# A change to a kernel

A Trainium2 kernel in Tile. Each change is traced through the code before it is run; then its result is given, and at the end why.

## The inputs

From the reference program:

~~~python
D_MODEL = 1024
BATCH = 1
SEQ = 1024
DEPTH = 1
CHUNK = 64
Q_BLOCK = 128
A_QK_DIM = 64
A_V_DIM = 2 * A_QK_DIM
A_HEADS = D_MODEL // 256
A_WIDTH = A_HEADS * A_V_DIM
B_HEAD_DIM = 64
B_HEADS = D_MODEL // 128
B_WIDTH = B_HEADS * B_HEAD_DIM
B_KV_RANK = D_MODEL // 8
IDX_HEADS = 8
IDX_DIM = 64
TOPK_MAX = 256
N_ALIBI_HEADS = A_HEADS + B_HEADS
IN_SPLITS = (
    A_HEADS * 2 * A_QK_DIM,
    A_HEADS * 2 * A_QK_DIM,
    A_WIDTH,
    B_WIDTH,
    B_KV_RANK,
    IDX_HEADS * IDX_DIM,
    IDX_DIM,
    IDX_HEADS,
    2 * D_MODEL,
)
IN_COLS = sum(IN_SPLITS)
N_GROUPS = 4
EXPERTS_PER_GROUP = 4
N_EXPERTS = N_GROUPS * EXPERTS_PER_GROUP
TOP_K_IN_GROUP = 2
D_FF_EXPERT = D_MODEL // 4
LN_EPS = 1e-5
RMS_EPS = 1e-5
DEEPNORM_ALPHA = (2.0 * DEPTH) ** 0.25
DEEPNORM_BETA = (8.0 * DEPTH) ** -0.25
kernel_name = "hybrid_diffattn_dsa_hmoe_block"
~~~

The reference program's inputs, by name, type and shape:

~~~text
x: float32 [1, 1024, 1024]
c: float32 [1, 1024]
ada_w: float32 [1, 1024, 6144]
ada_b: float32 [1, 6144]
w_in: float32 [1, 1024, 4808]
lambda_q1: float32 [1, 64]
lambda_k1: float32 [1, 64]
lambda_q2: float32 [1, 64]
lambda_k2: float32 [1, 64]
a_subln_g: float32 [1, 128]
kv_norm_g: float32 [1, 128]
w_uk: float32 [1, 128, 8, 64]
w_uv: float32 [1, 128, 8, 64]
w_a_proj: float32 [1, 512, 1024]
w_b_proj: float32 [1, 512, 1024]
w_o: float32 [1, 1024, 1024]
ln1_g: float32 [1, 1024]
ln1_b: float32 [1, 1024]
w_group: float32 [1, 1024, 4]
b_group: float32 [1, 4]
w_expert_router: float32 [1, 1024, 16]
b_expert_router: float32 [1, 16]
w_exp_gate: float32 [1, 16, 1024, 256]
w_exp_up: float32 [1, 16, 1024, 256]
w_exp_down: float32 [1, 16, 256, 1024]
ln2_g: float32 [1, 1024]
ln2_b: float32 [1, 1024]
~~~

## The kernel

This version passes the check below. Parts that the changes do not touch are left out, as marked.

~~~python
import math
from contextlib import ExitStack
import numpy as np
import concourse.bass as bass
import concourse.tile as tile
from concourse import mybir
from concourse.bass import ds
from concourse._compat import with_exitstack
FT = mybir.dt.float32
FR = mybir.dt.float32r
BF = mybir.dt.bfloat16
I32 = mybir.dt.int32
# ... lines 13 to 16 left out
OP = mybir.AluOpType
AX = mybir.AxisListType
PSUM = bass.MemoryType.PSUM
DRAM = bass.MemoryType.DRAM
T = 1024
D = 1024
KC = 8
# ... lines 24 to 30 left out
SL_A = [float(SLOPES[i]) for i in (0, 3, 6, 9)]
# ... lines 32 to 37 left out
MPACK_N = [1920, 1920, 384]
SLOTS = {"L": 16, "wr": 2, "wh": 2, "wl": 2, "X": 14, "P": 6, "b": 2}
HALVES = {"pt": 4, "sg": 4}
def run(*gens):
    for g in gens:
        for _ in g:
            pass
def chain(*gens):
    for g in gens:
        yield from g
def weave(*gens):
    live = [[0.0, n, g] for n, g in enumerate(gens)]
    while live:
        x = min(live)
        try:
            x[0] += next(x[2])
        except StopIteration:
            live.remove(x)
@with_exitstack
def block_kernel(ctx: ExitStack, tc, a, out, dbg=None):
    nc = tc.nc
    V, S, G, PE = nc.vector, nc.scalar, nc.gpsimd, nc.tensor
    dma = nc.sync.dma_start
    ET = mybir.EngineType
    cp = ctx.enter_context(tc.tile_pool(name="consts", bufs=1))
    sb = ctx.enter_context(tc.tile_pool(name="sb", bufs=1))
    ps = ctx.enter_context(tc.tile_pool(name="ps", bufs=1, space=PSUM))
    dr = ctx.enter_context(tc.tile_pool(name="dr", bufs=1, space=DRAM))
    def mark(n):
        if dbg:
            dbg(n)
    def s4(name, tag, shape=(128, 1024), dt=FT):
        return sb.tile(list(shape), dt, name=name, tag=tag, bufs=SLOTS[tag])
    def s2(name, tag, shape=(128, 512), dt=FT):
        return sb.tile(list(shape), dt, name=name, tag=tag, bufs=HALVES[tag])
# ... lines 73 to 85 left out
    def tiny(name, w=8, dt=FT, bufs=8, tag=None):
        return sb.tile([128, w], dt, name=name, tag=f"tiny{w}{tag or ''}", bufs=bufs)
    BANKS = {"mm": 2, "lg": 3, "tp": 2, "av": 1}
    def bank(name, tag, shape=(128, 512)):
        return ps.tile(list(shape), FT, name=name, tag=tag, bufs=BANKS[tag])
    def sub(o, i0, i1, e=V):
        e.tensor_tensor(o, i0, i1, op=OP.subtract)
    def copy(o, i, e=None):
        if e is None:
            S.activation(o, i, AF.Copy)
        else:
            e.tensor_copy(o, i)
# ... lines 98 to 101 left out
    def mm3(o, wh, wl, xh, xl, first, last):
        PE.matmul(o, wl, xh, start=first, stop=False)
        PE.matmul(o, wh, xl, start=False, stop=False)
        PE.matmul(o, wh, xh, start=False, stop=last)
# ... lines 106 to 112 left out
    G.iota(jp, pattern=[[1, 128]], base=0, channel_multiplier=-1)
    ident = cp.tile([128, 128], FT, name="ident")
    V.tensor_scalar(ident, jp, 0.0, None, op0=OP.is_equal)
    ident_bf = cp.tile([128, 128], BF, name="ident_bf")
    V.tensor_scalar(ident_bf, jp, 0.0, None, op0=OP.is_equal)
    tri = cp.tile([128, 128], BF, name="tri")
    V.tensor_scalar(tri, jp, 0.0, None, op0=OP.is_gt)
# ... lines 120 to 125 left out
    G.iota(iota_r, pattern=[[1, 128]], base=0, channel_multiplier=0, allow_small_or_imprecise_dtypes=True)
    dist = cp.tile([128, 1024], U16, name="dist")
    uh, ul = [None] * KC, [None] * KC
    def wload(src, n=1024, split=G):
        raw = s4("wraw", "wr")
        dma(raw[:, :n], src)
        h, l = s4("wh", "wh", dt=FR), s4("wl", "wl", dt=FR)
        copy(h[:, :n], raw[:, :n])
        sub(l[:, :n], raw[:, :n], h[:, :n], split)
        return h, l
    def proj(ch, use, split=G, w=None):
        h, l = w or wload(a["w_main"][ch], split=split)
        for half in range(2):
# ... lines 139 to 145 left out
    def split_psum(p, scale=None, n=128):
        h, l = s2("hl", "sg", dt=FR), s2("hl", "sg", dt=FR)
        if scale is None:
            copy(h[:n], p[:n])
            sub(l[:n], p[:n], h[:n])
        else:
            S.activation(h, p, AF.Copy, scale=scale)
            V.scalar_tensor_tensor(l, p, scale, h, op0=OP.mult, op1=OP.subtract)
        return h, l
    def spill(st, half, h, l, n=128):
        t = slice(half * 512, half * 512 + 512)
        dma(st[0, :n, t], h[:n].bitcast(FT))
        dma(st[1, :n, t], l[:n].bitcast(FT))
    def stage(name, n=128):
        return dr.tile([2, n, 1024], FT, name=name, tag=f"st_{name}", bufs=4)
    def stack(dst, st, off, outer):
        G.dma_start(dst, bass.AP(tensor=st.tensor, offset=st.offset + off, ap=[[outer, 2], [1024, 64], [1, 1024]]))
    def stack_q(dst, st):
        for s in range(2):
            stack(dst[s], st, s * 64 * 1024, 128 * 1024)
    def stack_k(hh, ll, st):
        for s in range(2):
            stack(hh[s], st, s * 64 * 1024, 0)
            stack(ll[s], st, (128 + s * 64) * 1024, 0)
# ... lines 170 to 188 left out
    def start_chunk(n, ch):
        src = a["w_ikw"] if ch is None else a["w_main"][ch]
        raw = s4("wraw", "wr")
# ... lines 192 to 195 left out
        sub(l[:, :nn], raw[:, :nn], h[:, :nn], G)
# ... lines 197 to 199 left out
    for n in range(3):
        tag = ("lg", "lg", "mm")[n]
        banks.append([bank("ps0", tag), bank("ps0", tag if n != 1 else "av")])
    def u_chunk(j):
        w = [s4("adaw", "X") for _ in range(2)]
        for i in range(2):
            dma(w[i], a["ada_a"][j, :, i * 1024:i * 1024 + 1024])
        xt = s4("xt", "X")
        dma(xt, a["xT"][:, j, :])
        acc = s2("mod", "pt")[:, 0:256]
        for k in range(KC):
# ... lines 211 to 215 left out
        p = bank("pmod", "tp", (128, 2))
# ... lines 217 to 220 left out
        h, l = s4("uh", "L", dt=FR), s4("ul", "L", dt=FR)
        V.tensor_scalar(xt, xt, modc[:, j, 1:2], modc[:, j, 0:1], op0=OP.mult, op1=OP.add)
        copy(h, xt)
        sub(l, xt, h, G)
        uh[j], ul[j] = h, l
    def u_mm(j, n):
        h, l, m = W0[n]
        c = slice(j * m, j * m + m)
        for half in range(2):
            t = slice(half * 512, half * 512 + 512)
            mm3(banks[n][half][:m], h[:, c], l[:, c], uh[j][:, t], ul[j][:, t], j == 0, j == KC - 1)
# ... lines 232 to 241 left out
    for j in range(3, KC):
# ... lines 243 to 248 left out
    for n in range(3):
        u_mm(KC - 1, n)
    dtmp = s4("dtmp", "X")
    G.iota(dtmp, pattern=[[1, 1024]], base=-896, channel_multiplier=-1, allow_small_or_imprecise_dtypes=True)
    S.activation(dist, dtmp, AF.Abs)
    for half in range(2):
        use_ikw(half, banks[0][half])
    ik = [s4("ik", "X", dt=FR) for _ in range(2)]
    stack(ik[0], ikst, 0, 0)
    stack(ik[1], ikst, 64 * 1024, 0)
    def iq_stacks(c):
        iq[2 * c], iq[2 * c + 1] = s4("iq", "X", dt=FR), s4("iq", "X", dt=FR)
        stack_q(iq[2 * c:2 * c + 2], iqst[c])
    for n in (1, 2):
        for half in range(2):
            h, l = split_psum(banks[n][half])
            spill(iqst[n - 1], half, h, l)
        iq_stacks(n - 1)
    mark("projections of the index queries")
    run(proj_hl(CH_IQ + 2, iqst[2], then=lambda: iq_stacks(2)), proj_hl(CH_IQ + 3, iqst[3], then=lambda: iq_stacks(3)))
    iw = cp.tile([128, 8, 8], FT, name="iw")
    p = bank("piw", "tp", (128, 64))
# ... lines 271 to 273 left out
    sc = [s4(f"sc{i}", "P") for i in range(5)]
    def scv(qb):
        i, o = PACK[qb]
        return sc[i][:, o:o + (qb + 1) * 128]
    def scores():
        for qb in range(2, NB):
            L = (qb + 1) * 128
            for c0 in range(0, L, 512):
                n = min(512, L - c0)
                acc = scv(qb)[:, c0:c0 + n]
                for h in range(8):
                    p = bank("psc", "lg")
                    q = iq[h][:, qb * 128:qb * 128 + 128]
                    PE.matmul(p[:, :n], q, ik[1][:, c0:c0 + n], start=True, stop=False)
                    PE.matmul(p[:, :n], q, ik[0][:, c0:c0 + n], start=False, stop=True)
                    r = s2("relu", "pt")
                    S.activation(r[:, :n], p[:, :n], AF.Relu)
                    w = iw[:, qb, h:h + 1]
                    if h == 0:
# ... lines 293 to 299 stand in the diff
        mark("top-k")
        hl = [s4(f"hl{i}", "X", (128, 2, 1024), U16) for i in range(5)]
        def part(qb, w):
            i, o = PACK[qb]
            return hl[i][:, w, o:o + (qb + 1) * 128]
        for i in range(5):
            n = PACK_N[i]
            m = s4("key", "X", dt=I32)
            V.tensor_scalar(m[:, :n], sc[i][:, :n].bitcast(I32), 31, 0x7FFFFFFF, op0=OP.arith_shift_right, op1=OP.bitwise_and)
            V.tensor_tensor(m[:, :n], m[:, :n], sc[i][:, :n].bitcast(I32), op=OP.bitwise_xor)
            mv = m[:, :n].bitcast(U16).rearrange("p (n two) -> p two n", two=2)
            copy(hl[i][:, 0, :n].bitcast(I16), mv[:, 1].bitcast(I16), V)
            copy(hl[i][:, 1, :n], mv[:, 0], V)
            yield 2.9 * n / 1024
        junk = s4("junk", "b", (128, 2048), BF)
        ones_row = junk[:, 1024:2048]
        V.memset(ones_row, 1.0)
        yield from search([7, 3, 2], [6, 5, 4], part, junk, ones_row)
    def search(*args):
        *groups, part, junk, ones_row = args
        NQ = 3
        def tk(name, dt=FT):
            return tiny(name, 4, dt=dt, tag="k", bufs=24)
        def count(gr, w, thr, signed):
            dst = tk("cnt")
            for i, qb in enumerate(gr):
                x = part(qb, w)
                if signed:
                    x = x.bitcast(I16)
                V.tensor_scalar(junk[:, :(qb + 1) * 128], x, thr[:, i:i + 1], None, op0=OP.is_ge, op1=OP.add,
                                accum_out=dst[:, i:i + 1])
            return dst[:, :NQ]
        def keep(x, dt=FT):
            t = cp.tile([128, 4], dt, name=x)
            return t[:, :NQ]
        thr, vhi, need, need2, tval = {}, {}, {}, {}, {}
        for g, gr in enumerate(groups):
            thr[g] = tk("thr")
            V.memset(thr[g], 0.0)
        for b in range(15, -1, -1):
            for g, gr in enumerate(groups):
# ... lines 341 to 344 left out
                yield 1.9
        for g, gr in enumerate(groups):
# ... lines 347 to 352 left out
            for i, qb in enumerate(gr):
                V.scalar_tensor_tensor(part(qb, 1), part(qb, 0).bitcast(I16), vhi[g][:, i:i + 1], part(qb, 1),
                                       op0=OP.is_equal, op1=OP.mult)
            yield 4.5
            thr[g] = tk("thr")
            V.memset(thr[g], 32768.0)
        for b in range(15, -1, -1):
            for g, gr in enumerate(groups):
# ... lines 361 to 366 left out
                yield 2.0
        for g, gr in enumerate(groups):
# ... lines 369 to 373 left out
            sub(need2[g], need[g], cnt)
# ... lines 375 to 383 left out
            yield 2.5
        for g, gr in enumerate(groups):
            for i, qb in enumerate(gr):
                L = (qb + 1) * 128
                t = tval[g][:, i:i + 1]
                eq = s2("eq", "pt", (128, 1024), BF)
                V.tensor_scalar(eq[:, :L], scv(qb), t, None, op0=OP.is_equal)
                cs = s4("cs", "b")
                V.tensor_tensor_scan(cs[:, :L], ones_row[:, :L], eq[:, :L], 0.0, OP.mult, OP.add)
                e2 = s2("e2", "pt", (128, 1024), BF)
                V.scalar_tensor_tensor(e2[:, :L], cs[:, :L], need2[g][:, i:i + 1], eq[:, :L], op0=OP.is_le, op1=OP.mult)
                V.scalar_tensor_tensor(eq[:, :L], scv(qb), t, e2[:, :L], op0=OP.is_gt, op1=OP.add)
                V.tensor_scalar(e2[:, :L], eq[:, :L], -1.0, -BIG, op0=OP.add, op1=OP.mult)
# ... lines 397 to 403 stand in the diff
        for j in range(n):
            PE.matmul(p[:, j:j + 1], src_sq[:, j * 128:j * 128 + 128], one_f[:, 1:2], start=True, stop=True)
        copy(dst, p, V)
    def kv():
# ... lines 408 to 413 stand in the diff
            sq = s2("cksq", "sg")
            S.activation(sq, ck[:, t], AF.Square)
            rms_cols(sq, ms[:, half * 4:half * 4 + 4])
        yield from proj(CH_KV, use)
        V.tensor_scalar(ms, ms, EPS, None, op0=OP.add)
        S.activation(ms, ms, AF.Sqrt)
        V.reciprocal(ms, ms)
        for half in range(2):
            t = slice(half * 512, half * 512 + 512)
            p = bank("pbc", "tp")
            for j in range(4):
# ... lines 425 to 433 stand in the diff
        for g in range(4):
            acc = s4("macc", "b")
            for k in range(KC):
                w = s4("adaw", "X")
                dma(w, a["ada_b"][g, k])
                if k == 0:
                    V.tensor_scalar(acc, w, cond[:, 0:1], None, op0=OP.mult)
                else:
                    V.scalar_tensor_tensor(acc, w, cond[:, k:k + 1], acc, op0=OP.mult, op1=OP.add)
                yield 0.0
            for q in range(2):
                p = bank("pmr", "av")
                PE.matmul(p[0:1], one_f[:, 0:1], acc[:, q * 512:q * 512 + 512], start=True, stop=True)
                br = s2("br", "sg")
                o = g * 1024 + q * 512
                dma(br[0:1], a["ada_brow"][0:1, o:o + 512])
                V.tensor_tensor(br[0:1], p[0:1], br[0:1], op=OP.add)
                dma(mod_d[0:1, o:o + 512], br[0:1])
    gates_d = dr.tile([16, 128, 1024], FT, name="gates_d")
    def gates():
        mark("gates")
        mr = mod_rows()
        for g in range(16):
            def use_g(half, p, g=g):
# ... lines 458 to 471 stand in the diff
    lp = lamt[:, 256:384]
    lt = cp.tile([128, 8], FT, name="lt")
    V.tensor_tensor(lp, lamt[:, 0:128], lamt[:, 128:256], op=OP.mult)
    V.reduce_sum(lt[:, 0:2], lp.rearrange("p (a b) -> p a b", a=2), axis=AX.X)
    S.activation(lt[:, 2:4], lt[:, 0:2], AF.Exp)
    nlam = cp.tile([128, 1], FT, name="nlam")
# ... lines 478 to 484 stand in the diff
        G.memset(t[0:64, 960:1024], BIG)
        return t
    def softmax_rows(q, hh, ll, bias, L, sel=None):
        P = s4("P", "P")
        mx = tiny("mx")
        for n_, c0 in enumerate(range(0, L, 512)):
            n = min(512, L - c0)
            p = bank("plg", "lg")
            PE.matmul(p[:, :n], q, ll[:, c0:c0 + n], start=True, stop=False)
            PE.matmul(p[:, :n], q, hh[:, c0:c0 + n], start=False, stop=sel is None)
            if sel is not None:
                PE.matmul(p[:, :n], ident_bf, sel[:, c0:c0 + n], start=False, stop=True)
            V.tensor_tensor_reduce(P[:, c0:c0 + n], p[:, :n], bias[:, c0:c0 + n], 1.0, mx[:, 5:6] if n_ else 3.0e38,
                                   OP.add, OP.min, mx[:, 0:1] if n_ or L <= 512 else mx[:, 5:6])
        S.activation(P[:, :L], P[:, :L], AF.Exp, bias=mx[:, 0:1], scale=-1.0, accum_out=mx[:, 1:2])
        return P, mx
    def transposed_pairs(Ps, i):
        for b0 in range(0, 2 * i + 2, 2):
            p = bank("ptr", "tp")
# ... lines 504 to 511 left out
            h, l = s2("pth", "pt", dt=FR), s2("ptl", "pt", dt=FR)
            copy(h[:, :n], p[:, :n])
            sub(l[:, :n], p[:, :n], h[:, :n])
            yield b0, 0, 256, h[:, 0:256], l[:, 0:256]
            if last:
                yield b0 + 1, 128, 128, h[:, 256:384], l[:, 256:384]
            else:
                yield b0 + 1, 0, 256, h[:, 256:512], l[:, 256:512]
    pend = []
    def pipelined(rows, tail):
        for i in range(4):
            Ps = []
            todo = pend.pop() if pend else iter(())
            for qb in (2 * i, 2 * i + 1):
                Ps.append(rows(qb))
                yield 0.5 + 0.28 * (qb + 1)
                for _ in range(2):
                    if next(todo, None):
                        yield 0.9
            for _ in todo:
                yield 0.9
            pend.append(tail(i, Ps))
    def flush():
        while pend:
# ... lines 536 to 541 stand in the diff
        q = [s4("aq", "X", dt=FR), s4("aq", "X", dt=FR)]
        vh, vl = s4("avh", "X", dt=FR), s4("avl", "X", dt=FR)
        hh, ll = [None, None], [None, None]
        for s in range(2):
            hh[s], ll[s] = s4("akh", "X", dt=FR), s4("akl", "X", dt=FR)
        stq, stk = stage("aq"), stage("ak")
        A[h] = (q, hh, ll, vh, vl)
        def use_v(half, p):
            vt = s2("vt", "sg")
            copy(vt, p)
            pv = bank("pvt", "tp")
            for j in range(4):
                PE.transpose(pv[:, j * 128:j * 128 + 128], vt[:, j * 128:j * 128 + 128], ident)
            t = slice(half * 512, half * 512 + 512)
            copy(vh[:, t], pv)
            sub(vl[:, t], pv, vh[:, t])
        yield from proj(CH_AV + h, use_v)
        yield from proj_hl(CH_AQ + h, stq, -0.125, then=lambda: stack_q(q, stq))
        yield from proj_hl(CH_AK + h, stk, then=lambda: stack_k(hh, ll, stk))
    def a_attend(h):
        mark("A attention")
        q, hh, ll, vh, vl = A.pop(h)
        bias = bias_tile(SL_A[h])
        def rows(qb):
            L = (qb + 1) * 128
            bv = bias[:, 896 - 128 * qb:1024]
            qs = slice(qb * 128, qb * 128 + 128)
            P0, m0 = softmax_rows(q[0][:, qs], hh[0], ll[0], bv, L)
            P1, m1 = softmax_rows(q[1][:, qs], hh[1], ll[1], bv, L)
            V.reciprocal(m0[:, 2:3], m0[:, 1:2])
            S.activation(P0[:, :L], P0[:, :L], AF.Copy, scale=m0[:, 2:3])
            V.reciprocal(m1[:, 2:3], m1[:, 1:2])
            V.tensor_tensor(m1[:, 3:4], m1[:, 2:3], nlam, op=OP.mult)
            V.scalar_tensor_tensor(P0[:, :L], P1[:, :L], m1[:, 3:4], P0[:, :L], op0=OP.mult, op1=OP.add)
            return P0
        def tail(i, Ps):
            y = bank("py", "av", (128, 256))
            last = 2 * i + 1
            for kb, c0, n, th, tl in transposed_pairs(Ps, i):
                if kb % 2 == 0 and kb:
                    yield True
                kv_ = slice(kb * 128, kb * 128 + 128)
                mm3(y[:, c0:c0 + n], vh[:, kv_], vl[:, kv_], th, tl, kb == 0, kb == last)
# ... lines 585 to 646 stand in the diff
            L = (qb + 1) * 128
            sel = None
# ... lines 649 to 659 stand in the diff
                    yield True
                st = v[kb // 4][:, kb % 4, s, :]
                PE.matmul(y[:, c0:c0 + n], st, tl, start=kb == 0, stop=False)
                PE.matmul(y[:, c0:c0 + n], st, th, start=False, stop=kb == last)
            tmp = sb.tile([128, 256], FT, name="yo", tag="yo", bufs=2)
            copy(tmp[s * 64:s * 64 + 64], y[64:128])
            V.tensor_tensor(yb[s * 64:s * 64 + 64, i * 256:i * 256 + 256], y[0:64], tmp[s * 64:s * 64 + 64], op=OP.add)
            yield True
# ... lines 668 to 676 stand in the diff
        for half in range(2):
            t = slice(half * 512, half * 512 + 512)
            p = bank("pbc", "tp")
            rr = s2("rr", "sg")
            r = rden[:, half * 4:half * 4 + 4, 2 * c:2 * c + 2].unsqueeze(3).to_broadcast([128, 4, 2, 64])
            copy(rr.rearrange("p (j s e) -> p j s e", j=4, s=2), r, G)
            for j in range(4):
                PE.transpose(p[:, j * 128:j * 128 + 128], rr[:, j * 128:j * 128 + 128], ident)
            V.tensor_tensor(yb[:, t], yb[:, t], p, op=OP.mult)
            copy(ybh[c][:, t], yb[:, t])
            sub(ybl[c][:, t], yb[:, t], ybh[c][:, t])
# ... lines 688 to 703 stand in the diff
        V.reciprocal(ms[:, 0], ms[:, 0])
        V.tensor_tensor(ms[:, 0], ms[:, 0], ms[:, 1], op=OP.mult)
        for h in range(4):
            oh, ol = s4("yah", "L", dt=FR), s4("yal", "L", dt=FR)
            yah.append(oh)
            yal.append(ol)
            for half in range(2):
                t = slice(half * 512, half * 512 + 512)
                y = s2("ya", "sg")
                dma(y, ya_d[h, :, t])
                p = bank("pbc", "tp")
                for j in range(4):
                    i = h * 8 + half * 4 + j
                    PE.transpose(p[:, j * 128:j * 128 + 128], ms[:, 0, i:i + 1].to_broadcast([128, 128]), ident)
                V.scalar_tensor_tensor(y, y, gsub, p, op0=OP.mult, op1=OP.mult)
# ... lines 719 to 758 stand in the diff
        tag = "b" if k == 0 else "P" if k < 3 else "L"
        raw = s4("wraw", "wr")
        dma(raw, a["w_o"][k])
        h_, l_ = s4("woh", tag, dt=FR), s4("wol", tag, dt=FR)
        copy(h_, raw)
        sub(l_, raw, h_)
        woh.append(h_)
        wol.append(l_)
    acc_d = dr.tile([1152, 1024], FT, name="acc_d")
    u2_d = dr.tile([1024, 1040], FT, name="u2_d")
    g1r = row(mod_d, 0, "L")
    gA, bA = row(a["rows"], 0, "L"), row(a["rows"], 1024, "L")
    gU, bU = row(mod_d, 2048, "L"), row(mod_d, 1024, "L")
    G.tensor_scalar(gU, gU, 1.0, None, op0=OP.add)
    tmp = s4("tmp", "L")
    V.tensor_tensor(tmp, bA, gU, op=OP.mult)
    V.tensor_tensor(bU, bU, tmp, op=OP.add)
    V.tensor_tensor(gU, gU, gA, op=OP.mult)
    G.tensor_scalar(gA, gA, ALPHA, None, op0=OP.mult)
    G.tensor_scalar(bA, bA, ALPHA, None, op0=OP.mult)
    wr = cp.tile([128, 8, 20], FT, name="wr")
    dma(wr, a["w_r"])
    brr = cp.tile([128, 20], FT, name="brr")
    dma(brr, a["b_r"][0:1, :].to_broadcast([128, 20]))
    rl = cp.tile([128, NB, 20], FT, name="rl")
    def norm_stats(r):
        st = tiny("bn", 12, bufs=4)
# ... lines 786 to 790 left out
        S.activation(mv[:, 3:4], mv[:, 2:3], AF.Sqrt)
        V.reciprocal(mv[:, 4:5], mv[:, 3:4])
        return mv
    def out_mm(tb, f, k, p):
        half, tt = tb // 4, (tb % 4) * 128
        fs = slice(f * 512, f * 512 + 512)
        mm3(p, mxh[half][k // 2][:, k % 2, tt:tt + 128], mxl[half][k // 2][:, k % 2, tt:tt + 128],
            woh[k][:, fs], wol[k][:, fs], k == 0, k == KC - 1)
    rt_ = {}
    def out_evac(tb, f, p):
        fs = slice(f * 512, f * 512 + 512)
        if f == 0:
            xr = s4("xr", "wr")
            dma(xr, a["x"][tb * 128:tb * 128 + 128, :])
            rt_[tb] = (xr, s4("r", ("wh", "wl")[tb % 2]))
        xr, r = rt_[tb]
        V.tensor_tensor(r[:, fs], p, g1r[:, fs], op=OP.mult)
    def out_norm(tb):
        xr, r = rt_[tb]
        V.scalar_tensor_tensor(r, xr, ALPHA, r, op0=OP.mult, op1=OP.add)
        mv = norm_stats(r)
        V.tensor_scalar(r, r, mv[:, 0:1], mv[:, 4:5], op0=OP.subtract, op1=OP.mult)
        V.tensor_tensor(xr, r, gA, op=OP.mult)
        V.tensor_tensor(r, r, gU, op=OP.mult)
        if tb < NB - 1:
            G.tensor_tensor(r, r, bU, op=OP.add)
        else:
            V.tensor_tensor(r, r, bU, op=OP.add)
        G.tensor_tensor(xr, xr, bA, op=OP.add)
        dma(u2_d[tb * 128:tb * 128 + 128, 0:1024], r)
        dma(acc_d[tb * 128:tb * 128 + 128, :], xr)
    def router(tb):
        xr, r = rt_.pop(tb)
        p2 = bank("prl", "av", (128, 20))
        for hf in range(2):
            ut = s2("ut", "pt")
            p = bank("put", "tp")
# ... lines 828 to 831 left out
            for k in range(4):
                PE.matmul(p2, ut[:, k * 128:k * 128 + 128], wr[:, hf * 4 + k, :], start=hf + k == 0, stop=hf * 4 + k == KC - 1)
        V.tensor_tensor(rl[:, tb, :], p2, brr, op=OP.add)
    zt = s2("zt", "sg")
    G.memset(zt, 0.0)
    for f in range(2):
        dma(acc_d[1024:1152, f * 512:f * 512 + 512], zt)
    pb = {(tb, f): bank("po", "mm" if tb == 0 else "lg") for tb in range(2) for f in range(2)}
    for k in range(KC):
# ... lines 841 to 847 left out
    for tb in range(2, NB):
        for f in range(2):
            p = bank("po", "mm")
            for k in range(KC):
# ... lines 852 to 860 left out
    mark("routing")
    rt, big, E = carve("X", ((16, NB, 4), FT), ((NB, 4, 4), FT), ((3, NB, 16), FT))
    E = [E[:, k] for k in range(3)]
    comb, Eb, base, idv = carve("X", ((NB, 16), FT), ((18, 16), BF), ((NB, 16), FT), ((2, 128), FT))
# ... lines 865 to 868 left out
    desc4 = cp.tile([128, NB, 4], FT, name="desc4")
    G.iota(desc4, pattern=[[0, NB], [-1, 4]], base=4, channel_multiplier=0, allow_small_or_imprecise_dtypes=True)
    r1 = cp.tile([128, 12, NB], FT, name="r1")
    def first_max(x, oh, mx, tmp):
        V.reduce_max(mx, x, axis=AX.X)
        V.tensor_tensor(oh, x, b4(mx), op=OP.is_equal)
        V.tensor_tensor(oh, oh, desc4, op=OP.mult)
        V.reduce_max(tmp, oh, axis=AX.X)
        V.tensor_tensor(oh, oh, b4(tmp), op=OP.is_equal)
# ... lines 878 to 881 left out
    S.activation(rv(1), rv(1), AF.Exp)
    V.reduce_sum(r1[:, 2], rv(1), axis=AX.X)
    V.reciprocal(r1[:, 2], r1[:, 2])
    V.tensor_tensor(big, el, rv(0).unsqueeze(3).to_broadcast([128, NB, 4, 4]), op=OP.mult)
    V.reduce_sum(rv(2), big.rearrange("p b g e -> p b e g"), axis=AX.X)
    first_max(rv(2), rv(3), r1[:, 3], r1[:, 1])
    V.scalar_tensor_tensor(rv(4), rv(3), -3.0e38, rv(2), op0=OP.mult, op1=OP.add)
    first_max(rv(4), rv(5), r1[:, 4], r1[:, 1])
    V.tensor_tensor(r1[:, 5], r1[:, 4], r1[:, 3], op=OP.subtract)
    S.activation(r1[:, 5], r1[:, 5], AF.Exp)
# ... lines 892 to 900 left out
    V.tensor_tensor(comb, comb, E[2], op=OP.add)
    dma(u2_d.rearrange("(b p) c -> p b c", p=128)[:, :, 1024:1040], comb)
    V.memset(Eb, 0.0)
    V.tensor_tensor(Eb[:, 8:16], E[0], E[1], op=OP.add)
    pfx = bank("pfx", "mm", (128, NB + 1, 16))
# ... lines 906 to 908 left out
    G.iota(base, pattern=[[0, NB], [1024, 16]], base=0, channel_multiplier=0, allow_small_or_imprecise_dtypes=True)
    V.tensor_tensor(base, pfx[:, 0:8, :], base, op=OP.add)
    cnt16 = cp.tile([128, 16], FT, name="cnt16")
    copy(cnt16, pfx[:, 8, :], V)
    tok = cp.tile([128, NB], FT, name="tok")
    G.iota(tok, pattern=[[128, NB]], base=1, channel_multiplier=1, allow_small_or_imprecise_dtypes=True)
    colr = cp.tile([128, 2, NB], FT, name="colr")
    remr = cp.tile([128, 2, NB], FT, name="remr")
    for k in range(2):
        V.tensor_tensor(E[k], E[k], base, op=OP.mult)
        V.reduce_sum(r1[:, 9 + k], E[k], axis=AX.X)
    posi = cp.tile([128, 2, NB], I32, name="posi")
    posj = cp.tile([128, 2, NB], I32, name="posj")
    copy(posi, r1[:, 9:11], V)
    V.tensor_scalar(posj, posi, 7, None, op0=OP.logical_shift_right)
    V.tensor_scalar(posi, posi, 127, None, op0=OP.bitwise_and)
    copy(colr, posj, V)
    copy(remr, posi, V)
    pidx = bank("pidx", "lg", (128, 128))
# ... lines 928 to 935 stand in the diff
            n_ += 1
    pcol = cp.tile([128, 1], FT, name="pcol")
    G.iota(pcol, pattern=[[0, 1]], base=1025, channel_multiplier=1, allow_small_or_imprecise_dtypes=True)
    idxg = cp.tile([128, 128], U32, name="idxg")
    idxs = cp.tile([128, 128], U32, name="idxs")
    V.tensor_scalar(idv[:, 0], pidx, -1.0, 0.0, op0=OP.add, op1=OP.max)
    copy(idxg, idv[:, 0], V)
    V.tensor_scalar(idv[:, 1], pidx, 0.0, pcol, op0=OP.is_equal, op1=OP.mult)
    V.scalar_tensor_tensor(idv[:, 1], pidx, -1.0, idv[:, 1], op0=OP.add, op1=OP.add)
    copy(idxs, idv[:, 1], V)
    mark("experts")
    g2r = row(mod_d, 3072, "b")
    cj, sel16, ocol, obf, flb = carve("X", ((8,), FT), ((16,), FT), ((16,), FT), ((16,), BF), ((2,), BF))
    lsti = cp.tile([128, 40], I32, name="lsti")
    pj, qj = carve("X", ((2,), I32), ((2,), I32))
    G.iota(pj[:, 0:1], pattern=[[0, 1]], base=0, channel_multiplier=1)
# ... lines 952 to 956 left out
    V.tensor_tensor(sel16, sel16, cnt16, op=OP.mult)
    V.reduce_sum(cj[:, 2:3], sel16, axis=AX.X)
# ... lines 959 to 963 left out
    pov = bank("pov", "av", (128, 20))
# ... lines 965 to 973 left out
    def load_expert(src, tag):
        wh, wl = [], []
        for q in range(6):
            raw = s4("eraw", "P")
            dma(raw, src(q))
            h_, l_ = s4("ewh", tag, dt=FR), s4("ewl", tag, dt=FR)
            copy(h_, raw)
            sub(l_, raw, h_)
            wh.append(h_)
            wl.append(l_)
        return wh, wl
    def gather(ig):
        xg = s4("xg", "L", (128, 1040))
        G.indirect_dma_start(out=xg, out_offset=None, in_=u2_d, in_offset=bass.IndirectOffsetOnAxis(ap=ig, axis=0))
        return xg
    def transpose_x(xg):
        xh, xl = s4("xh", "wh", dt=FR), s4("xl", "wl", dt=FR)
        for hf in range(2):
            p = bank("pxt", "tp")
            for k in range(4):
                PE.transpose(p[:, k * 128:k * 128 + 128], xg[:, (hf * 4 + k) * 128:(hf * 4 + k) * 128 + 128], ident)
            t = slice(hf * 512, hf * 512 + 512)
            copy(xh[:, t], p)
            sub(xl[:, t], p, xh[:, t])
        return xh, xl
    def gate_up(w, x):
        (wh, wl), (xh, xl) = w, x
        p = bank("pgu", "lg")
        for k in range(KC):
            ws = slice((k % 2) * 512, (k % 2) * 512 + 512)
            mm3(p, xh[:, k * 128:k * 128 + 128], xl[:, k * 128:k * 128 + 128], wh[k // 2][:, ws], wl[k // 2][:, ws],
                k == 0, k == KC - 1)
        sg = s2("sg", "sg", (128, 256))
        S.activation(sg, p[:, 0:256], AF.Silu)
        V.tensor_tensor(sg, sg, p[:, 256:512], op=OP.mult)
        return sg
    def hidden(sg):
        p = bank("pht", "av", (128, 256))
        for k in range(2):
            PE.transpose(p[:, k * 128:k * 128 + 128], sg[:, k * 128:k * 128 + 128], ident)
        hh, hl_ = s2("hh", "pt", (128, 256), FR), s2("hl", "pt", (128, 256), FR)
        copy(hh, p)
        sub(hl_, p, hh)
        return hh, hl_
    def down(w, h, wcol, isc):
        (wh, wl), (hh, hl_) = w, h
        ot = s4("ot", "wr")
        for f in range(2):
            p = bank("pdn", "mm")
            fs = slice(f * 512, f * 512 + 512)
            for k in range(2):
                hs = slice(k * 128, k * 128 + 128)
                mm3(p, hh[:, hs], hl_[:, hs], wh[4 + k][:, fs], wl[4 + k][:, fs], k == 0, k == 1)
            V.scalar_tensor_tensor(ot[:, fs], p, wcol, g2r[:, fs], op0=OP.mult, op1=OP.mult)
        G.indirect_dma_start(out=acc_d, out_offset=bass.IndirectOffsetOnAxis(ap=isc, axis=0), in_=ot, in_offset=None,
# ... lines 1029 to 1080 left out
    lg = row(a["rows"], 2048, "P")
# ... lines 1082 to 1087 left out
        V.tensor_tensor(r, r, lg, op=OP.mult)
        G.tensor_tensor(r, r, lb, op=OP.add)
# ... lines 1090 to 1134 left out
~~~

## The check

Each version is built for the chip and then run in the instruction-level simulator with its race detector on. The run must end, and the outputs must be finite and agree with the reference within bounds. A version can fail by a data race, a semaphore race, a deadlock, NaN or inf, wrong values, a read of memory that it has not written, or a refusal by the build. The simulator fills memory that was never written with NaN and refuses most reads of bytes that still belong to an earlier tile. Tile gives a tile its slot at its first write; tiles of one tag take their slots in the order in which the code first writes them, while other ready work may be reordered; a deadlock over slots is found when the kernel is built.

## Change 1, to the kernel above

~~~diff
--- before.py
+++ after.py
@@ -293,7 +293,7 @@
                         V.tensor_scalar(acc, r[:, :n], w, 0.0, op0=OP.mult, op1=OP.add)
                     else:
                         V.scalar_tensor_tensor(acc, r[:, :n], w, acc, op0=OP.mult, op1=OP.add)
-                    yield n / 512 * 0.17
+                    yield n / 512 * 0.6
             V.memset(scv(qb)[0:64, L - 64:L], -3.0e38)
     mask_d = dr.tile([3, 128, 2048], BF, name="mask_d")
     def topk():
@@ -397,7 +397,7 @@
                 j, o = MPACK[qb]
                 G.dma_start(mask_d[j, :, o:o + L], e2[:, :L])
                 yield L / 1024 * 4.7
-    ckst = stage("ck")
+    ck2 = []
     def rms_cols(src_sq, dst):
         n = src_sq.shape[1] // 128
         p = bank("prms", "tp", (128, n))
@@ -408,6 +408,8 @@
         mark("latent")
         ms = cp.tile([128, 8], FT, name="ckms")
         ck = s4("ck", "X")
+        ckh, ckl = s4("ckh", "X", dt=FR), s4("ckl", "X", dt=FR)
+        ck2.extend((ckh, ckl))
         def use(half, p):
             t = slice(half * 512, half * 512 + 512)
             copy(ck[:, t], p)
@@ -425,9 +427,43 @@
                 b = half * 4 + j
                 PE.transpose(p[:, j * 128:j * 128 + 128], ms[:, b:b + 1].to_broadcast([128, 128]), ident)
             V.scalar_tensor_tensor(ck[:, t], ck[:, t], gkv, p, op0=OP.mult, op1=OP.mult)
-            h, l = split_psum(ck[:, t])
-            spill(ckst, half, h, l)
+            copy(ckh[:, t], ck[:, t])
+            sub(ckl[:, t], ck[:, t], ckh[:, t])
         yield 2.0
+    bv_d = dr.tile([4, 2, 128, 1024], FT, name="bv_d")
+    bk_d = [stage("bk") for _ in range(4)]
+    def b_keys():
+        mark("B keys")
+        uw = []
+        for n in ("w_uk", "w_uv"):
+            t = s4(n, "X", (128, 2, 512), FR)
+            raw = s2(n, "sg")
+            dma(raw, a[n])
+            copy(t[:, 0], raw)
+            sub(t[:, 1], raw, t[:, 0])
+            uw.append(t)
+        uk, uv = uw
+        ckh, ckl = ck2
+        for c in range(4):
+            cs = slice(c * 128, c * 128 + 128)
+            for half in range(2):
+                t = slice(half * 512, half * 512 + 512)
+                p = bank("pbk", "mm")
+                mm3(p, uk[:, 0, cs], uk[:, 1, cs], ckh[:, t], ckl[:, t], True, True)
+                h_, l_ = split_psum(p)
+                spill(bk_d[c], half, h_, l_)
+                yield 0.7
+                p = bank("pbv", "mm", (128, 4, 128))
+                for k in range(4):
+                    kc = slice((half * 4 + k) * 128, (half * 4 + k) * 128 + 128)
+                    mm3(p[:, k], ckh[:, kc], ckl[:, kc], uv[:, 0, cs], uv[:, 1, cs], True, True)
+                for q in range(2):
+                    v = s2("bvs", "sg", (128, 2, 2, 128), FR)
+                    pr = p[:, 2 * q:2 * q + 2].rearrange("p k (h e) -> p k h e", h=2)
+                    copy(v[:, :, :, 0:64], pr)
+                    sub(v[:, :, :, 64:128], pr, v[:, :, :, 0:64])
+                    dma(bv_d[c, half, :, q * 512:q * 512 + 512], v.rearrange("p a b c -> p (a b c)").bitcast(FT))
+                yield 1.3
     mod_d = dr.tile([1, 4096], FT, name="mod_d")
     def mod_rows():
         mark("mod rows")
@@ -458,14 +494,14 @@
                 o = s2("gt", "sg")
                 S.activation(o, p, AF.Sigmoid)
                 dma(gates_d[g, :, half * 512:half * 512 + 512], o)
-                for _ in range(2):
+                for _ in range(4):
                     next(mr, None)
             yield from proj(CH_G + g, use_g)
         yield from mr
     bq_d = [stage("bq") for _ in range(4)]
-    def b_queries():
+    def b_queries(cs):
         mark("bq")
-        for c in range(4):
+        for c in cs:
             yield from proj_hl(CH_BQ + c, bq_d[c], -0.125)
     lamt = s2("lamt", "sg")
     dma(lamt[:, 0:256], a["lam"][0:1, :].to_broadcast([128, 256]))
@@ -478,7 +514,7 @@
     sub(lt[:, 4:5], lt[:, 2:3], lt[:, 3:4])
     V.tensor_scalar(nlam, lt[:, 4:5], LAM_INIT, -1.0, op0=OP.add, op1=OP.mult)
     mark("scores")
-    weave(chain(scores(), topk()), chain(kv(), gates(), b_queries()))
+    weave(chain(scores(), (1.4 * y for y in topk())), chain(kv(), gates(), b_queries((0, 1)), b_keys()))
     def bias_tile(slope):
         t = s4("bias", "b")
         S.activation(t, dist, AF.Copy, scale=slope)
@@ -536,6 +572,8 @@
             for _ in pend.pop():
                 yield 0.9
     ya_d = dr.tile([4, 128, 1024], FT, name="ya_d")
+    yams = cp.tile([128, 2, 32], FT, name="yams")
+    done = set()
     A = {}
     def a_project(h):
         mark("A projections")
@@ -585,62 +623,39 @@
             yo = sb.tile([128, 256], FT, name="yo", tag="yo", bufs=2)
             copy(yo, y)
             dma(ya_d[h, :, i * 256:i * 256 + 256], yo)
+            sq = sb.tile([128, 256], FT, name="yq", tag="yo", bufs=2)
+            S.activation(sq, yo, AF.Square)
+            V.tensor_scalar(sq, sq, 3.0e38, None, op0=OP.min)
+            rms_cols(sq, yams[:, 0, h * 8 + 2 * i:h * 8 + 2 * i + 2])
+            done.add((h, i))
             yield True
         return pipelined(rows, tail)
-    ck, uw = [], {}
-    def b_weights():
-        mark("B weights")
-        for n, tag in (("w_uk", "wr"), ("w_uv", "wl")):
-            t = uw[n] = s4(n, tag, (128, 2, 512), FR)
-            raw = s2(n, "sg")
-            dma(raw, a[n])
-            copy(t[:, 0], raw)
-            sub(t[:, 1], raw, t[:, 0])
-        for i in range(2):
-            ck.append(s4("ck", "X", dt=FR))
-            G.dma_start(ck[i], ckst[i])
-        yield 1.0
-    B = {}
+    B, bvt = {}, {}
     msk = []
     def load_masks():
-        for j, tag in ((0, "wh"), (1, "wh"), (2, "wl")):
-            t = s4("mask", tag, (128, 2048), BF)
+        for j, tag in ((0, "wh"), (1, "wh"), (2, "")):
+            if tag:
+                t = s4("mask", tag, (128, 2048), BF)
+            else:
+                t = sb.tile([128, MPACK_N[j]], BF, name="mask2", tag="oh", bufs=3)
             dma(t[:, :MPACK_N[j]], mask_d[j, :, :MPACK_N[j]])
             msk.append(t)
-    def b_project(c):
-        mark("B projections")
-        cs = slice(c * 128, c * 128 + 128)
-        (ckh, ckl), uk, uv = ck, uw["w_uk"], uw["w_uv"]
-        q = [s4("bq", "X", dt=FR), s4("bq", "X", dt=FR)]
-        v = [s4("bv", "X", (128, 4, 2, 128), FR) for _ in range(2)]
-        hh, ll = [None, None], [None, None]
-        for s in range(2):
-            hh[s], ll[s] = s4("bkh", "X", dt=FR), s4("bkl", "X", dt=FR)
-        B[c] = (q, hh, ll, v)
-        stack_q(q, bq_d[c])
-        for half in range(2):
-            p = bank("pbv", "mm", (128, 4, 128))
-            for k in range(4):
-                kc = slice((half * 4 + k) * 128, (half * 4 + k) * 128 + 128)
-                mm3(p[:, k], ckh[:, kc], ckl[:, kc], uv[:, 0, cs], uv[:, 1, cs], True, True)
-            pr = p.rearrange("p k (h e) -> p k h e", h=2)
-            copy(v[half][:, :, :, 0:64], pr)
-            sub(v[half][:, :, :, 64:128], pr, v[half][:, :, :, 0:64])
-            yield 1.3
-        stk = stage("bk")
-        for half in range(2):
-            t = slice(half * 512, half * 512 + 512)
-            p = bank("pbk", "mm")
-            mm3(p, uk[:, 0, cs], uk[:, 1, cs], ckh[:, t], ckl[:, t], True, True)
-            h_, l_ = split_psum(p)
-            spill(stk, half, h_, l_)
-            yield 0.7
-        stack_k(hh, ll, stk)
+    def b_load(c, s):
+        if s == 0:
+            bvt[c] = [s4("bv", "X", (128, 4, 2, 128), FR) for _ in range(2)]
+            for half in range(2):
+                G.dma_start(bvt[c][half].rearrange("p a b c -> p (a b c)"), bv_d[c, half])
+        q, hh, ll = [s4("bqkk"[:2] + n, "X", dt=FR) for n in "qhl"]
+        B[c, s] = q, hh, ll
+        stack(q, bq_d[c], s * 64 * 1024, 128 * 1024)
+        stack(hh, bk_d[c], s * 64 * 1024, 0)
+        stack(ll, bk_d[c], (128 + s * 64) * 1024, 0)
     rden = cp.tile([128, NB, 8], FT, name="rden")
     ybh, ybl = [None] * 4, [None] * 4
     def b_attend(c, s, yb):
         mark("B attention")
-        q, hh, ll, v = B[c]
+        q, hh, ll = B.pop((c, s))
+        v = bvt[c]
         hd = 2 * c + s
         bias = bias_tile(SL_B[hd])
         def rows(qb):
@@ -649,11 +664,11 @@
             if qb >= 2:
                 j, o = MPACK[qb]
                 sel = msk[j][:, o:o + L]
-            P, m = softmax_rows(q[s][:, qb * 128:qb * 128 + 128], hh[s], ll[s], bias[:, 896 - 128 * qb:1024], L, sel)
+            P, m = softmax_rows(q[:, qb * 128:qb * 128 + 128], hh, ll, bias[:, 896 - 128 * qb:1024], L, sel)
             V.reciprocal(rden[:, qb, hd:hd + 1], m[:, 1:2])
             return P
         def tail(i, Ps):
-            y = bank("pyb", "mm", (128, 256))
+            y = bank("pyb", "av", (128, 256))
             last = 2 * i + 1
             for kb, c0, n, th, tl in transposed_pairs(Ps, i):
                 if kb % 2 == 0 and kb:
@@ -668,9 +683,13 @@
             if s == 1 and i == 3:
                 b_scale(c, yb)
         return pipelined(rows, tail)
-    def b_attend2(c):
-        yb = s4("yb", "P")
-        for s in range(2):
+    heads = [(c, s) for c in range(4) for s in range(2)]
+    def b_main():
+        for n, (c, s) in enumerate(heads):
+            if s == 0:
+                yb = s4("yb", "P")
+            if n + 1 < len(heads):
+                b_load(*heads[n + 1])
             yield from b_attend(c, s, yb)
     def b_scale(c, yb):
         ybh[c], ybl[c] = s4("ybh", "L", dt=FR), s4("ybl", "L", dt=FR)
@@ -688,16 +707,9 @@
     yah, yal = [], []
     def a_norm():
         mark("A norm")
-        ms = cp.tile([128, 2, 32], FT, name="yams")
-        for h in range(4):
-            for half in range(2):
-                t = slice(half * 512, half * 512 + 512)
-                y = s2("ya", "sg")
-                dma(y, ya_d[h, :, t])
-                S.activation(y, y, AF.Square)
-                V.tensor_scalar(y, y, 3.0e38, None, op0=OP.min)
-                rms_cols(y, ms[:, 0, h * 8 + half * 4:h * 8 + half * 4 + 4])
-                yield 1.0
+        ms = yams
+        while (3, 3) not in done:
+            yield 1.0
         V.tensor_scalar(ms[:, 1], ms[:, 0], 2.27e36, 1.0 - LAM_INIT, op0=OP.is_lt, op1=OP.mult)
         V.tensor_scalar(ms[:, 0], ms[:, 0], EPS, None, op0=OP.add)
         S.activation(ms[:, 0], ms[:, 0], AF.Sqrt)
@@ -719,40 +731,57 @@
                 copy(oh[:, t], y)
                 sub(ol[:, t], y, oh[:, t])
                 yield 1.5
+    def merge_a():
+        mark("merge A")
+        for c in range(KC):
+            raw = s4("wraw", "wr")[:, 0:512]
+            w = s4("wab", "wl", (128, 2, 512), FR)
+            dma(raw, a["w_ab"][c, :, 0:512])
+            copy(w[:, 0], raw)
+            sub(w[:, 1], raw, w[:, 0], G)
+            for half in range(2):
+                t = slice(half * 512, half * 512 + 512)
+                g = s2("gate", "sg")
+                dma(g, gates_d[c, :, t])
+                p = bank("pab", "mm")
+                for k in range(4):
+                    cs = slice(k * 128, k * 128 + 128)
+                    mm3(p, w[:, 0, cs], w[:, 1, cs], yah[k][:, t], yal[k][:, t], k == 0, k == 3)
+                V.tensor_tensor(g, p, g, op=OP.mult)
+                dma(gates_d[c, :, t], g)
+                yield 9.0
     run(a_project(0))
     for h in range(3):
         weave(a_attend(h), a_project(h + 1))
+    b_load(0, 0)
+    weave(a_attend(3), b_queries((2, 3)))
     load_masks()
-    weave(a_attend(3), chain(b_weights(), b_project(0)))
-    run(flush())
-    for c in range(4):
-        side = [b_project(c + 1)] if c < 3 else []
-        if c == 1:
-            side.append(a_norm())
-        weave(b_attend2(c), chain(*side))
+    weave(b_main(), chain(a_norm(), merge_a()))
     run(flush())
     mark("merge")
     def mixed(name):
         return [[s4(name, "X" if half == 0 or k < 3 else "P", (128, 2, 512), FR) for k in range(4)] for half in range(2)]
     mxh, mxl = mixed("mxh"), mixed("mxl")
     for c in range(KC):
-        wh, wl = wload(a["w_ab"][c], split=V)
+        raw = s4("wraw", "wr")[:, 0:512]
+        w = s4("wab", "wl", (128, 2, 512), FR)
+        dma(raw, a["w_ab"][c, :, 512:1024])
+        copy(w[:, 0], raw)
+        sub(w[:, 1], raw, w[:, 0], G)
         for half in range(2):
             t = slice(half * 512, half * 512 + 512)
-            part_ = []
-            for b, (xh, xl) in enumerate(((yah, yal), (ybh, ybl))):
-                g = s2("gate", "sg")
-                dma(g, gates_d[b * 8 + c, :, t])
-                p = bank("pab", "mm")
-                for k in range(4):
-                    cs = slice((b * 4 + k) * 128, (b * 4 + k) * 128 + 128)
-                    mm3(p, wh[:, cs], wl[:, cs], xh[k][:, t], xl[k][:, t], k == 0, k == 3)
-                V.tensor_tensor(g, p, g, op=OP.mult)
-                part_.append(g)
-            G.tensor_tensor(part_[0], part_[0], part_[1], op=OP.add)
+            ga, g = s2("gate", "sg"), s2("gate", "sg")
+            dma(ga, gates_d[c, :, t])
+            dma(g, gates_d[8 + c, :, t])
+            p = bank("pab", "mm")
+            for k in range(4):
+                cs = slice(k * 128, k * 128 + 128)
+                mm3(p, w[:, 0, cs], w[:, 1, cs], ybh[k][:, t], ybl[k][:, t], k == 0, k == 3)
+            V.tensor_tensor(g, p, g, op=OP.mult)
+            V.tensor_tensor(g, g, ga, op=OP.add)
             h_ = mxh[half][c // 2][:, c % 2, :]
-            copy(h_, part_[0])
-            sub(mxl[half][c // 2][:, c % 2, :], part_[0], h_)
+            copy(h_, g)
+            sub(mxl[half][c // 2][:, c % 2, :], g, h_)
     mark("w_o")
     woh, wol = [], []
     for k in range(KC):
@@ -928,8 +957,8 @@
     n_ = 0
     for k in range(2):
         for b in range(NB):
-            A_ = sb.tile([128, 128], FR, name="ohA", tag="ohA", bufs=2)
-            B_ = sb.tile([128, 128], FR, name="ohB", tag="ohB", bufs=2)
+            A_ = sb.tile([128, 128], FR, name="ohA", tag="oh", bufs=3)
+            B_ = sb.tile([128, 128], FR, name="ohB", tag="oh", bufs=3)
             V.tensor_scalar(A_, iota_r, remr[:, k, b:b + 1], None, op0=OP.is_equal)
             V.tensor_scalar(B_, iota_r, colr[:, k, b:b + 1], tok[:, b:b + 1], op0=OP.is_equal, op1=OP.mult)
             PE.matmul(pidx, A_, B_, start=n_ == 0, stop=n_ == 15)
~~~

### Trace

1. The hunks in order.
- Yield weights in `scores` and a factor 1.4 on `topk` alter only interleaving.
- `ckst` goes; `ckh, ckl` stay in SBUF under tag X.
- `b_keys` is new: tags X and sg, banks mm, DRAM `bv_d` and `bk_d`.
- `gates` advances `mr` four times per half instead of two.
- `b_queries` takes a list; chunks 2 and 3 move beside `a_attend(3)`.
- `yams` and `done` are created early; the A tail adds `sq` (tag yo) and `rms_cols` (bank tp).
- `b_weights` and `b_project` go; `b_load` reads DRAM copies. Mask 2 moves from tag wl to tag oh.
- `pyb` moves from mm to av; `b_main` replaces `b_attend2`.
- `a_norm` loses its first pass; `merge_a` writes gated A products back to `gates_d[c]`; `merge` handles only the B half.
- One-hot tiles share tag oh, 3 slots.

2. X slots in the first weave (14). During `scores`, 8 `iq` and 2 `ik` are live. `kv` adds `ck`, `ckh`, `ckl`: 13. Is there room for `adaw`? One slot remains, and each `adaw` is read by one vector instruction before the next is written, so one suffices. After `kv`, `ck` is dead: 12. If `b_keys` starts before `scores` ends, `w_uk` and `w_uv` make 14; `mod_rows` has finished, since `gates` ends with `yield from mr`. In `topk`, 5 `hl`, one `key`, `ckh`, `ckl`, two weights and one `adaw` make 11. This fits.

3. Tag b (2 slots): `junk` is held through `search`, and `macc` and `cs` share the other slot. If `cs` is first written while `macc` is open, it waits for that accumulation. The later steps of `macc` need `adaw` and `cond`, not `cs`. No cycle. `mr` yields 32 times; four per half gives up to 128 calls, and `next(mr, None)` tolerates the end.

4. `b_keys` layout. `p` is (128,4,128), 2 KiB, one bank. Each `mm3(p[:, k], ..., True, True)` starts and closes its own group; the groups are sequential, so one start clearing the bank's bits harms no open sum, by the Trainium skill's PSUM page. For q=0, `pr` is [128,2,2,64]; `v[:, :, :, 0:64]` has that shape. Flattened, `v` index is k'*256+h*128+e, stored at q*512. For k=3: q=1, k'=1, column 512+256=768=3*256, which is where `bvt` as (128,4,2,128) has k=3. The halves go to `bv_d[c, half]`, and the tail reads `v[kb // 4][:, kb % 4, s, :]`. Consistent.

5. Loads with a type change: `G.dma_start(bvt[c][half]..., bv_d[c, half])` is float32 into float32r. The Trainium skill's DMA page counts a float32r destination as a cast, allowed only from GpSimd. `b_load` uses G here and through `stack`. The stores bitcast float32r to FT, so `dma` on sync does not cast. Legal.

6. Stage buffers: `bk_d` takes 4 stages with `bufs=4`, likewise `bq_d`. `b_load` uses outer 128*1024 with offset s*64*1024 for q, and outer 0 with offset (128+s*64)*1024 for low keys, which match `stack_q` and `stack_k`. `bq_d[0]` and `bk_d[0]` are written in the first weave, before `b_load(0, 0)`. `bq_d[2]` is written beside `a_attend(3)`; its first load, (2,0), comes at n=3 in `b_main`. Written first each time.

7. X slots at `b_load(0, 0)`. Head 3 of A holds 8: q 2, v 2, keys 4. Head 2's last tail is still in `pend` and holds `vh, vl`: 10. Then `bv` 2, q, hh, ll: 15, one above 14. Does this deadlock? The fifteenth, `ll`, must wait for head 2's `vh` or `vl`. Their last readers are in the tail popped at i=0 of `a_attend(3)`. That tail needs bank av, banks tp, tag pt, tag yo and already written P tiles; none needs `ll`, and no later X tile is needed. Does G order close a loop, with `bias_tile`'s `G.memset` behind the waiting DMA? Only if the instruction waiting for a slot were placed ahead of ready ones; slot allocation happens with scheduling, and other ready work may go first. The tail itself does not read the bias. No data cycle exists.

8. X in `b_main`. At n=0: A head 3's v 2, `bv` 2, three for (0,0), three for (0,1): 10. At n=1: `bv` of c=0 and 1 is 4, (0,1) 3, (1,0) 3: 10. Middle and last trips are no larger; n=7 loads nothing. `mixed` then takes 14 X after the flush, all B readers being written before.

9. Tag P (6): two pending rows, two current and `yb` make 5. The next `yb` is first written in its own tail, after `b_scale` of the previous one, because `pipelined` drains `todo` before appending. In A, two pending, one finished, P0 and P1 make 5. Fits.

10. Bank av has one slot. `py` of A head 3's last tail ends before the first `pyb` begins, since tails run one at a time. `merge_a` uses mm and `a_norm` uses tp, so nothing else in that weave holds av.

11. The statistics: `sq` is (128,256), so n=2 and the destination is `h * 8 + 2 * i` plus 2 columns. The last is 24+6..31; width 32. The consumer reads `i = h * 8 + half * 4 + j`, token block half*4+j, the same index. `sq` and `yo` use the two yo slots; a tile that takes `yo`'s slot waits for the DMA and Square. `a_norm` spins until (3,3) is in `done`, set by the tail popped in the first B head, so every column has been written in code order before its read. The spin yields 1.0 each time, so `weave` advances `b_main`.

12. Tag L (16): `uh`, `ul` are last read by `b_queries((2, 3))`, before any `yah`. Then 4+4 `yah/yal` and 4+4 `ybh/ybl` make 16. Closed.

13. Masks: tag wh holds two through B; `merge_a` uses wr and wl only, of the weight tags. Mask 2 has 384 columns; qb=2 has L=384, and 1024+896, 768+640+512 and 384 give `MPACK_N`. Tag oh is 3 x 768 = 2304 bytes against 2048 before, so growth is 256 bytes; the total cannot be formed from the printed lines. One-hots need two slots per trip, and masks are dead by then.

14. `merge_a`: `w_ab` columns 0:512 are b=0, k=0..3; `merge` takes 512:1024 for b=1. The write-back to `gates_d[c, :, t]` comes from the tile that was loaded there and multiplied, so read precedes write by data; the later `dma(ga, ...)` reads a Tile-tracked tensor. `V.tensor_tensor(g, p, g)` has one PSUM input. The G subtract reads only SBUF. `mxh/mxl` receive A+B as before.

15. No fault was found. The riskiest new access is the slot for `ll` in `b_load(0, 0)`, fifteenth of 14; it closes on `todo = pend.pop() if pend else iter(())`, whose tail frees head 2's `vh, vl` without needing it. Smaller doubts are the 256 bytes of growth and omitted users of `ckst`. The forecast is a pass.

Verdict before the run: it passes the check (chance of passing: 84 in 100).

### Result

The version passed the check.

## Why change 1 passed

A near version deadlocked:

~~~text
DeadlockException: Deadlock detected!
Tile wraw_6333 (needed by I-6335, InstDMACopy from kernel.py::739) is waiting for a slot of tag 'wr' of pool 'sb' (bufs=2); all of that tag's slots are held by wraw_5548, wraw_5795.
Tile wh_5550 (needed by I-5552, InstActivation from kernel.py::95) is waiting for a slot of tag 'wh' (without tag= or offset=, a tile's tag is its name) of pool 'sb' (bufs=2); all of that tag's slots are held by mask_5510, mask_5512.
Tile plg_6285 (needed by I-6286, InstMatmult from kernel.py::529) is waiting for a slot of tag 'lg' of pool 'ps' (bufs=3); all of that tag's slots are held by plg_6189, plg_6210, plg_6215.
[cut]
~~~

From that version to this one:

~~~diff
--- before.py
+++ after.py
@@ -754,7 +754,7 @@
     for h in range(3):
         weave(a_attend(h), a_project(h + 1))
-    load_masks()
     b_load(0, 0)
     weave(a_attend(3), b_queries((2, 3)))
+    load_masks()
     weave(b_main(), chain(a_norm(), merge_a()))
     run(flush())
~~~

The easiest place to break is the last schedule: `weave(a_attend(3), b_queries((2, 3)))` must stand before `load_masks()`. `load_masks` puts two masks in tag wh, which has two slots (`"wh": 2`), and `sel = msk[j][:, o:o + L]` reads them in every B head up to the last. `b_queries` projects through `proj_hl`, whose body is left out; `proj` splits its weights with `wload`, which writes a tile `s4("wh", "wh", dt=FR)`.

In the near version `load_masks()` came first. The message shows it: `wh_5550` waits for tag wh, "held by mask_5510, mask_5512". The masks free only after the last B head. That head needs `bq_d[3]`, which `b_queries((2, 3))` must still write, so the cycle closes. The wait of `wraw_6333` fits a knock-on: `wraw_5548` is likely the raw tile whose split stands still, and `wraw_6333` likely belongs to `merge_a`. Why the three `plg` tiles stay held is not pinned by the cut message.

In this version the query weights take and leave wh before the masks are written, and of the weight tags `merge_a` uses only wr and wl. The rule comes from the check's description, the code's slot counts and the message: tiles of one tag get slots in written order. A slot frees only after its tile's last use, read or write.

On a chip. No chip run of this version is shown, and a pass in the simulator leaves that open.

The trace in hindsight. Step 13 came nearest to the deciding place: "tag wh holds two through B; `merge_a` uses wr and wl only". It left out the other wh user, `b_queries((2, 3))`, and the position of `load_masks()` after it, so the real risk was not closed. Step 15 named the slot for `ll` in `b_load(0, 0)` as riskiest; the near version has the same `b_load(0, 0)`, and the printed part of its message names no X tile. Steps 12 and 13 rested partly on left-out lines, for the body of `proj` and for the space total. The pass settles, for the checker, the fifteenth X tile, the 256 bytes of growth and the doubt about users of `ckst`.

To carry over. When projections are moved later and long-lived tiles share their weight tag, check that every projection that needs that tag is written before those tiles take its slots, above all when their last readers depend on the projection's result.
